# A change to a kernel

A Trainium2 kernel in raw Bass. Each change is traced through the code before it is run; then its result is given, and at the end why.

## The inputs

From the reference program:

~~~python
D_MODEL = 1024
BATCH = 1
SEQ = 256
DEPTH = 2
A_HEADS = 4
A_HEAD_DIM = 128
D_A = A_HEADS * A_HEAD_DIM
CHUNK = 128
B_GROUPS = 4
D_B = D_MODEL - D_A
B_CONV = 3
D_IN_AB = 2 * D_A + 3 * D_B
D_RNN = D_MODEL
LRU_HEADS = 8
LRU_HEAD_DIM = D_RNN // LRU_HEADS
C_CONV = 4
LRU_C = 8.0
N_GROUPS = 4
EXPERTS_PER_GROUP = 8
N_EXPERTS = N_GROUPS * EXPERTS_PER_GROUP
TOP_K = 2
D_EXPERT = 512
MOE_BLOCK = 128
N_EVEN = (DEPTH + 1) // 2
N_ODD = DEPTH // 2
EPS = 1e-6
POOL_WINDOWS = (2, 4, 8, 16)
POOL_GROUPS = len(POOL_WINDOWS)
POOL_GROUP_DIM = D_MODEL // 8
POOL_DIM = POOL_GROUPS * POOL_GROUP_DIM
POOL_WMAX = max(POOL_WINDOWS)
HEAD_DIM = 64
N_Q_HEADS = D_MODEL // 128
N_KV_HEADS = 2
GQA_GROUP = N_Q_HEADS // N_KV_HEADS
ATTN_DIM = N_Q_HEADS * HEAD_DIM
KV_DIM = N_KV_HEADS * HEAD_DIM
WINDOW = 128
BLOCK = 128
ROPE_THETA = 500000.0
ROT_DIM = HEAD_DIM // 4
N_BRANCHES = 2
IN_DIM = POOL_DIM + ATTN_DIM + 2 * KV_DIM + N_BRANCHES * D_MODEL
D_FF = 2816
def setup_inputs(seed=0):
    out = dict(first_inputs(seed))
    for name, value in second_inputs(seed + 1).items():
        if name != "x":
            out[name + "_2"] = value
    return out
def setup_inputs(seed=0):
    import zlib
    import numpy as np
    out = dict(_drawn_inputs(seed))
    spreads = {}
    factors = {'c_b_a': 8.0,
     'c_b_x': 5.849,
     'moe_b_rg': 4.089,
     'q_norm_2': 8.0,
     'k_norm_2': 8.0,
     'sinks_2': 46.118}
    for name, (base, spread) in spreads.items():
        noise = np.random.default_rng([zlib.crc32(name.encode()), seed]).standard_normal(out[name].shape)
        drawn = base * np.exp(spread * noise) if base else spread * noise
        out[name] = __import__('jax').numpy.asarray(drawn.astype(out[name].dtype))
    for name, factor in factors.items():
        out[name] = (out[name] * factor).astype(out[name].dtype)
    return out
~~~

## The kernel

This version passes the check below. Parts that the changes do not touch are left out, as marked.

~~~python
import numpy as np
import concourse.bass as bass
from concourse import mybir
from concourse.alu_op_type import AluOpType as ALU
F32 = mybir.dt.float32
I32 = mybir.dt.int32
BF16 = mybir.dt.bfloat16
F32R = mybir.dt.float32r
ACTF = mybir.ActivationFunctionType
X = mybir.AxisListType.X
P = 128
D = 1024
KD = D // P
T = 256
# ... lines 15 to 25 left out
D_FF = 2816
GF = 2
N_GRP = D_FF // P // GF
# ... lines 29 to 39 left out
EXP_F = KD * D_EXP
# ... lines 41 to 77 left out
def dense_chunks():
# ... lines 79 to 84 left out
    def rows(n, l, g):
        return lambda f: of_rows(f(n, l)[g * GF * P:(g + 1) * GF * P])
# ... lines 87 to 90 left out
    chunks = []
    chunks += [(("ab", j), wide("ab_w_in", 0, 2 * CHUNK, j), j > 0) for j in range(2)]
    chunks += [(("ab", 2 + j), cols("ab_w_in", 0, c * CHUNK), True) for j, c in enumerate((0, 1, 6, 7, 8, 9, 4, 5))]
    chunks += [(("ab", 10 + c), cols("ab_w_out", 0, c * CHUNK), True) for c in range(4)]
    chunks += [(("lru", c), cols("c_w_in", 0, (4 + c) * CHUNK), c > 0) for c in range(4)]
# ... lines 96 to 104 stand in the diff
                for kind, g in ffn_order:
                    piece = rows(w + "_down_2", l, g) if kind == "d" else cols(w + "_gu_2", l, g * CHUNK + (D_FF if kind == "u" else 0))
                    chunks.append(((s, kind, g), piece, (s, kind, g) != ("f10", "g", 0)))
                continue
            chunks += [((s, j), wide("w_in_2", l, 2 * CHUNK, j), True) for j in range(2)]
            chunks += [((s, 2 + j), cols("w_in_2", l, c * CHUNK), True) for j, c in enumerate([4, 0, 1] + list(range(5, 13)))]
# ... lines 111 to 119 left out
    def up(self, *event):
        self.n += self.step
        self.at[event] = self.n
        return self.sem
# ... lines 124 to 128 left out
    def wait_ge(self, signal, *event):
        value = signal.value(event)
        if self.seen.get(signal.name, 0) < value:
            self.seen[signal.name] = value
            self.e.wait_ge(signal.sem, value)
def build(nc, a, out, known):
    G, V, S, TE = nc.gpsimd, nc.vector, nc.scalar, nc.tensor
    PE, ACT, DVE, POOL, SP = (Waiting(e) for e in (nc.tensor, nc.scalar, nc.vector, nc.gpsimd, nc.sync))
    mm = nc.tensor.matmul
# ... lines 138 to 142 left out
    products = signal("products")
    rounded = signal("rounded")
    acted = signal("acted")
    remainder = signal("remainder")
    vec = signal("vec")
# ... lines 148 to 163 left out
    def place(name, n, dt=F32, at=None):
        if at is None:
            at = top[0]
            top[0] += (4 * n + 63) // 64 * 64
        return nc.alloc_sbuf_tensor_at(name, [P, n], dt, offset=at)[:, :], at
    def k_view(ap, n):
        return ap.rearrange("p (k n) -> p k n", n=n)
    consts, _ = place("consts", n_const)
    small, _ = place("small", n_small)
    xflat, _ = place("xT", KD * T)
    hflat, h_at = place("hT", KD * T)
    xT, hT = k_view(xflat, T), k_view(hflat, T)
    work, work_at = place("work", WORK_F)
    rinv, _ = place("rinv", T + 8)
    root_inverse, rinv, of_token = rinv, rinv[:, 0:T], rinv[:, T:T + TT]
    both = [place(n, KD)[0] for n in ("gain_both", "gain_squared")]
    most_tokens, _ = place("most_tokens", 2, I32)
    zeros, _ = place("zeros", 256, F32)
    zeros = nc.alloc_sbuf_tensor_at("zeros16", [P, 512], BF16, offset=_)[:, :]
    probe, _ = place("probe", 1)
    n_route = KD * (N_GROUPS + N_EXP)
    routers, _ = place("routers", 2 * n_route)
    w_route = [k_view(routers[:, l * n_route:(l + 1) * n_route], N_GROUPS + N_EXP) for l in range(2)]
    dense, dense_at = place("dense_ring", RING * RING_F)
    dense_ring = [dense[:, s * RING_F:(s + 1) * RING_F] for s in range(RING)]
    ring3, ring3_at = place("expert_ring_a", 3 * EXP_F)
    lent, lent_at = place("expert_ring_b", 3 * EXP_F)
    spare_place, spare_at = place("spare_place", EXP_F)
    assert top[0] <= nc.sbuf_top
    expert_ring = [m[:, s * EXP_F:(s + 1) * EXP_F] for m in (ring3, lent) for s in range(3)]
    extra = [dense[:, s * EXP_F:(s + 1) * EXP_F] for s in range(3)]
    further_places = [work[:, 0:EXP_F], spare_place]
    w_halves = [[place(f"w_{h}{i}", RING_F, F32R, where + 4 * j * RING_F)[0] for j, h in enumerate(("hi", "lo"))]
                for i, where in enumerate((lent_at, lent_at + 8 * RING_F, spare_at))]
# ... lines 198 to 205 stand in the diff
    again_done = {(l, tag): (nc.alloc_semaphore(f"pe_{tag}{l}"), nc.alloc_semaphore(f"act_{tag}{l}"),
                             nc.alloc_semaphore(f"dve_{tag}{l}"),
                             [nc.alloc_semaphore(f"matrix{s}_{tag}{l}") for s in range(RING)],
                             nc.alloc_semaphore(f"shift_{tag}{l}"))
                  for l in range(2) for tag in ("more", "rest")}
# ... lines 211 to 233 left out
    xs = k_view(wk(KD * P), P)
    y_slots = wk(D)
    silu_g, hid, hidT = ([wk(2 * P) for _ in range(2)] for _ in range(3))
# ... lines 237 to 239 left out
    lg = k_view(wk(TT * ROWS * PER_GROUP), ROWS * PER_GROUP)
    posm, gates, chosen = (k_view(wk(TT * N_EXP), N_EXP) for _ in range(3))
    one1 = k_view(wk(TT * ROWS * PER_GROUP), ROWS * PER_GROUP)
    rest_of, one2 = (k_view(m[:, 0:TT * ROWS * PER_GROUP], ROWS * PER_GROUP) for m in hid)
    gmx = k_view(wk(TT * 8), 8)
    col_of = [gmx[:, :, i:i + 1] for i in range(8)]
    row_max, row_max2, row_rank = (k_view(wk(TT * ROWS), ROWS) for _ in range(3))
# ... lines 247 to 253 left out
    square_sum, final_sum = work[:, NORM_F:NORM_F + 2 * T], work[:, NORM_F + 2 * T:NORM_F + 3 * T]
    root, mean_of = work[:, NORM_F + 3 * T:NORM_F + 4 * T + TT], final_sum
    rinv_squared = final_sum
    rinv_final = work[:, 4096:4096 + T]
    silu_f = [work[:, i * GF * T:(i + 1) * GF * T] for i in range(2)]
# ... lines 259 to 264 stand in the diff
    at[0] = 0
    heads = wk(2 * TT * U * HD, scratch)
    qk = of_tokens(heads)
    qkT = k_view(heads[:, TT * U * HD:], T)
    merged = heads[:, 0:KD * T].rearrange("p (k t) -> p k t", k=KD)
# ... lines 270 to 272 left out
    sig = k_view(wk(16 * T, scratch), T)
# ... lines 274 to 278 left out
    poolT = k_view(wk(4 * T), T)
    poolY, oT = ([k_view(m[:, j * 4 * T:(j + 1) * 4 * T], T) for j in range(2)]
                 for m in (place("poolY", 8 * T, F32R, ring3_at)[0], place("oT", 8 * T, F32R, h_at)[0]))
    v_tok = k_view(wk(TT * P), P)
# ... lines 283 to 285 left out
    y_halves = [k_view(place(f"y_{h}", KD * T, F32R, work_at + 4 * j * KD * T)[0], T) for j, h in enumerate(("hi", "lo"))]
# ... lines 287 to 292 left out
    place_of = {key: n % RING for n, key in enumerate(order)}
    halved = [key for key, _, split in chunks if split]
    early = [key for key in halved if key[0] in ("ab", "lru")]
    halves_of = {key: n % 2 for n, key in enumerate(early)} | {key: n % 3 for n, key in enumerate(halved[len(early):])}
    held_by, held_before = {}, {}
    for key in halved:
# ... lines 299 to 301 left out
    FIRST = {"ab": ("ab", 0), "lru": ("lru", 0), "f10": ("f10", "g", 0)}
# ... lines 303 to 307 left out
        return key[1] in ("d", "wp", "wa") or key[0] in AS_COLUMNS and key[1] in (0, 1)
# ... lines 309 to 321 left out
    before = dict(zip(STAGES, ["in"] + STAGES))
# ... lines 323 to 347 left out
        DVE.seen[vec.name] = vec.n
# ... lines 349 to 351 left out
    def pair(ap, q):
        return ap[:, 2 * q:2 * q + 2, :]
    whole_h = view(work, 0, KD)
    def two(b):
        return b.rearrange("p (f t) -> p f t", f=2)
# ... lines 357 to 359 left out
    def places(l):
# ... lines 361 to 371 left out
        last, after = {}, []
# ... lines 373 to 390 left out
    def pe_program(_):
        emptied = [()] * 8
        def claim(b, *by):
            if emptied[b]:
                PE.wait_ge(*emptied[b])
            emptied[b] = by
# ... lines 397 to 401 left out
        def triple(o, w, x, start, stop, **kw):
            mm(o, w[0], x[0], start=start, stop=False, **kw)
            mm(o, w[0], x[1], start=False, stop=False, **kw)
            return mm(o, w[1], x[0], start=False, stop=stop, **kw)
# ... lines 406 to 419 left out
        def tile_products(key, b, ready, x=h_halves, ks=range(KD), between=None):
            w = weights(key)
            for f in range(2):
                if f and between:
                    between()
                PE.wait_ge(remainder, key, f)
# ... lines 426 to 430 left out
        def split_products(key, b, s, between=None):
            w = weights(key)
            for f in range(2):
                if f and between:
                    between()
                PE.wait_ge(rounded, key, f)
                for k in range(KD):
                    PE.wait_ge(remainder, "h", s, k)
                    mm(bank[b + f], w[0][:, f, k, :], h_pairs[:, k, :], start=k == 0, stop=False)
                PE.wait_ge(remainder, key, f)
# ... lines 441 to 443 left out
        def token_products(key, b, s):
            w = weights(key)
            PE.wait_ge(remainder, key, 1)
            for tt in range(TT):
                for k in range(KD):
                    PE.wait_ge(remainder, "h", s, k)
# ... lines 450 to 453 left out
        def wide_products(key, b, s):
            w = [k_view(m, 2 * CHUNK) for m in w_halves[halves_of[key]]]
            for tt in range(TT):
                for k in range(KD // 2):
                    kd = key[1] * KD // 2 + k
                    PE.wait_ge(remainder, key, k // 2)
                    PE.wait_ge(remainder, "h", s, kd)
# ... lines 461 to 465 left out
        def project(s, first, ready, ks=range(KD), x=h_halves):
# ... lines 467 to 565 left out
        def whole_by_rows(key, b, ready, x):
            w = k_view(slot(key), CHUNK)
            PE.wait_ge(dense_loaded[place_of[key]], *key)
            for k in range(KD):
                PE.wait_ge(*ready(k))
                for f in range(2):
                    ins = mm(bank[b][:, f * T:(f + 1) * T], w[:, k, f * P:(f + 1) * P], x[:, k, :], start=k == f == 0, stop=False,
                             skip_group_check=True)
# ... lines 574 to 596 left out
        def moe(l):
# ... lines 598 to 613 left out
            mm(b7[:, 2 * N_EXP:3 * N_EXP], C("ones"), chosen[:, 1, :], start=False, stop=True).then_inc(
# ... lines 615 to 629 left out
        def gate_up(pr, m, matrix, ks=range(KD)):
# ... lines 631 to 659 left out
        def quad(l, qd):
# ... lines 661 to 670 left out
            for pr in range(2):
                claim(2 + pr, vec, "hid", l, qd, pr)
                for m in range(2):
# ... lines 674 to 681 left out
                    if 2 * qd + pr + m == 0:
                        gate_up(pr, m, matrix, range(KD // 2)).then_inc(products.up("gu", l, 0, 0, "half"), 1)
                        gate_up(pr, m, matrix, range(KD // 2, KD)).then_inc(products.up("gu", l, 0, 0), 1)
                        continue
                    gate_up(pr, m, matrix).then_inc(products.up("gu", l, 2 * qd + pr, m), 1)
                PE.wait_ge(vec, "hid", l, qd, pr)
                claim(4, vec, "hidT", l, qd, pr)
                transposes(4, hid[pr]).then_inc(products.up("hidT", l, qd, pr), 1)
# ... lines 690 to 701 left out
                down_pair(pr, matrix).then_inc(products.up("down", l, 2 * qd + pr), 1)
# ... lines 703 to 708 left out
        def last_up(l, pr):
# ... lines 710 to 714 left out
            ins.then_inc(products.up("gu", l, LAST_PAIR, 1), 1)
        def last_down(l, pr):
# ... lines 717 to 721 left out
            ins.then_inc(products.up("down", l, LAST_PAIR), 1)
# ... lines 723 to 728 left out
        def further(l, tag, passes):
            fp, fa, fv, fm, _ = again_done[l, tag]
            with TE.Fori(0, passes) as p:
                with TE.Fori(0, QUADS) as g:
# ... lines 733 to 739 left out
                    for pr in range(2):
# ... lines 741 to 745 left out
                        transposes(4, hid[pr]).then_inc(fp, 1)
# ... lines 747 to 750 left out
                    for q, b in enumerate((5, 0, 1, 4)):
# ... lines 752 to 754 left out
        def ffn(s):
            def gate_up_of(g):
                mean_in = ("g", 1) if s == "f10" else None
                for kind, b in GLU_BANK.items():
                    key = (s, kind[0], g)
                    for f in range(2):
                        claim(b + f, *((acted, "part") if key in AS_LOADED else (vec, "joined")), s, kind, g)
                    if key in AS_LOADED:
                        first_products(s, b)
                    else:
                        split_products(key, b, s, (lambda: square_mean(s, 7)) if key[1:] == mean_in else None)
# ... lines 766 to 795 stand in the diff
                b = 1 + j if j < 3 else 6 + j % 2
                if j < 2:
                    if j == 0:
                        claim(1, acted, "qkv", s, 0)
                        claim(2, acted, "qkv", s, 1)
# ... lines 801 to 803 left out
                elif j == 2:
                    claim(b, acted, "qkv", s, j)
                    token_products((s, j), b, s)
                else:
                    claim(b, vec, *(("u", s, j) if j < 5 else ("scaled", s, j)))
                    tile_products((s, j), b, h_of(s))
                if j == 7:
                    PE.wait_ge(vec, "rope", s)
                    for tt in range(TT):
                        for j0, j1 in ((0, 4), (4, 5)):
                            bq = 1 + 2 * tt + j0 // 4
                            claim(bq, acted, "qkT", s, tt, j0)
# ... lines 816 to 819 left out
                if j == 8:
                    PE.wait_ge(acted, "qkT", s, 1, 4)
                    for b in range(6):
                        claim(b, vec, "score", s, *((1, b) if b < 4 else (0, b - 4)))
                    for i in range(4):
                        for g in range(2):
                            r = slice(g * HD, (g + 1) * HD)
                            mm(bank[2 * g + i // 2][:, (i % 2) * 2 * P:(i % 2 + 1) * 2 * P], qkT[r, i, P:2 * P], qkT[r, 4, :],
                               start=True, stop=True)
                            ins = mm(bank[4 + g][:, i * P:(i + 1) * P], qkT[r, i, 0:P], qkT[r, 4, 0:P],
                                     start=True, stop=True)
                    ins.then_inc(products.up("scores", s), 1)
                if j == 10:
                    PE.wait_ge(dense_loaded[place_of[s, "pool_w"]], s, "pool_w")
                    wp = k_view(slot((s, "pool_w"))[:, 0:4 * P], P)
                    PE.wait_ge(pooled, "pool", s)
                    for b in range(2):
                        claim(b, remainder, "poolY", s, 2 * b + 1)
                    for g in range(4):
                        ins = mm(bank[g // 2][:, (g % 2) * T:(g % 2 + 1) * T], wp[:, g, :], poolT[:, g, :], start=True, stop=True)
                    ins.then_inc(products.up("poolY", s), 1)
            PE.wait_ge(remainder, "poolY", s, 3)
# ... lines 842 to 857 left out
            claim(4, remainder, "oT", s, 0)
            claim(5, remainder, "oT", s, 1)
            for j in range(4):
                for g in range(2):
# ... lines 862 to 864 left out
                    mm(o[:, 0:P], v[0], pT_of(0, h, 0), start=True, stop=True)
                    mm(o[:, P:2 * P], v[0], pT_of(1, h, 0), start=True, stop=False)
                    ins = mm(o[:, P:2 * P], v[1], pT_of(1, h, 1), start=False, stop=True)
# ... lines 868 to 870 left out
            PE.wait_ge(remainder, "oT", s, 1)
            for i in range(4):
                branch(s, 1, i)
            project(s, 13, lambda k: (remainder, "merged", s, k // 2), x=y_halves)
        def branch(s, br, i):
            name, x = (("wp", poolY), ("wa", oT))[br]
            c, q = divmod(i, 2)
            key = (s, name, c)
            PE.wait_ge(remainder, key, 1)
            w = [k_view(m, 512) for m in w_halves[halves_of[key]]]
            b = BRANCH_BANK[br][i]
            claim(b, vec, "merge", s, br, i)
            for f in range(2):
                for k in range(4):
                    ins = triple(bank[b][:, f * T:(f + 1) * T], [v[:, k, (2 * q + f) * P:(2 * q + f + 1) * P] for v in w],
# ... lines 886 to 891 left out
                lru()
        for l in range(2):
            ffn(f"f1{l}")
            mix(l)
            ffn(f"f2{l}")
    def used(key, f):
        if by_rows(key) and key[1] in (0, 1) or key[0][0] == "m" and key[1] == 2:
            return key, 1
        if key[1] == "d" and key[2] == N_GRP - 1:
            return key, "q", 3
        if key[1] in ("wp", "wa"):
            return "branch", key[0], int(key[1] == "wa"), 2 * key[2] + 1
        return key, f
    def act_program(_):
        probes = [0]
        def table(function):
# ... lines 908 to 911 left out
        def hi(key, halves=(0, 1)):
            ACT.wait_ge(dense_loaded[place_of[key]], *key)
            for f in halves:
                if held_before[key]:
                    ACT.wait_ge(products, *used(held_before[key], f))
                if key[0] in ("lru", "f10"):
                    where = ("b", halves_of[key]) if halves_of[key] < 2 else ("w", 1)
                    ACT.wait_ge(products, *last_of(0 if key[0] == "lru" else 1, *where))
                S.copy(half_of(key, f, 0), tile_of(slot(key), key, f)).then_inc(rounded.up(key, f), 1)
        def square_for_tokens(s, q):
# ... lines 922 to 924 left out
            S.activation(pair(squares_of_moe, q), pair(xT, q), ACTF.Square).then_inc(acted.up("sq", s, q), 1)
        def gained(s, q):
# ... lines 927 to 929 left out
            elif s == "f10":
                ACT.wait_ge(products, *last_of(1, "b", 2))
                ACT.wait_ge(vec, "gain_both")
            elif halves_free[s]:
                ACT.wait_ge(products, *halves_free[s])
            for k in (2 * q, 2 * q + 1):
                S.activation(h_halves[0][:, k, :], xT[:, k, :], ACTF.Copy, scale=GAIN[s][:, k:k + 1]).then_inc(
                    rounded.up("h", s, k), 1)
        def whole(s, ks=range(KD)):
            for k in ks:
                ACT.wait_ge(*x_event(s, k // 2))
                if s == "f10":
                    ACT.wait_ge(vec, "gain_both")
                S.activation(whole_h[:, k, :], xT[:, k, :], ACTF.Copy, scale=GAIN[s][:, k:k + 1]).then_inc(
                    acted.up("whole", s, k), 1)
        def squares(s):
            if s in hT_free:
                ACT.wait_ge(*hT_free[s])
            elif s != "ab":
                ACT.wait_ge(products, "ms", before[s])
            for q in range(4):
                S.activation(pair(hT, q), pair(xT, q), ACTF.Square).then_inc(acted.up("sq", s, q), 1)
# ... lines 952 to 955 left out
        def ab():
# ... lines 957 to 972 left out
            for j in range(2):
                hi(("ab", 4 + j))
                ACT.wait_ge(vec, "us", j)
                S.activation(pair(ab_y, j), pair(ab_y, j), ACTF.Gelu_apprx_tanh).then_inc(acted.up("u", j), 1)
            ACT.wait_ge(products, "wsT")
            S.copy(wsT.rearrange("p h t -> p (h t)"), bank[2]).then_inc(acted.up("wsT"), 1)
# ... lines 979 to 989 left out
            for q in range(4):
                ACT.wait_ge(products, ("ab", 9), 1)
                ACT.wait_ge(vec, *(("yb", q - 2) if q > 1 else ("ya", 2 * q + 1)))
                S.copy(pair(h_halves[0], q), pair(ab_y, q)).then_inc(rounded.up("y", q), 1)
# ... lines 994 to 1005 left out
        def lru():
# ... lines 1007 to 1053 left out
            for g in range(4):
                ACT.wait_ge(vec, "factor", g)
                S.activation(pair(hT, g), pair(hT, g), ACTF.Sqrt).then_inc(acted.up("root", g), 1)
            for j in range(4):
                ACT.wait_ge(vec, "scaled_gate", j)
                S.activation(pair(lru_gate, j), pair(lru_gate, j), ACTF.Gelu_apprx_tanh).then_inc(acted.up("gelu", j), 1)
            for g in range(4):
                ACT.wait_ge(vec, "gy", g)
                ACT.wait_ge(products, ("lru", 7), 1)
                S.copy(pair(h_halves[0], g), pair(lru_gate, g)).then_inc(rounded.up("gy", g), 1)
# ... lines 1064 to 1093 left out
        def quad(l, qd):
            ACT.wait_ge(products, "gather", l, qd, 0)
            if qd:
                ACT.wait_ge(products, "gu", l, 2 * qd - 1, 1)
            S.copy(xs[:, 0:4, :].rearrange("p k c -> p (k c)"), bank[0]).then_inc(acted.up("xs", l, qd), 1)
# ... lines 1099 to 1101 left out
            S.copy(spread, bank[5][:, 0:T]).then_inc(acted.up("spread", l, qd), 1)
            for pr in range(2):
                ACT.wait_ge(products, "gu", l, 2 * qd + pr, 1)
                if qd:
                    ACT.wait_ge(vec, "hid", l, qd - 1, pr)
                silu_of(pr).then_inc(acted.up("silu", l, qd, pr), 1)
            ACT.wait_ge(products, "down", l, 2 * qd + 1)
            S.copy(y_slots[:, 0:512], bank[6]).then_inc(acted.up("y", l, qd), 1)
# ... lines 1110 to 1115 left out
        def further(l, tag, passes):
            fp, fa, fv, _, _ = again_done[l, tag]
            with S.Fori(0, passes) as p:
                with S.Fori(0, QUADS) as g:
                    it = p * QUADS + g
                    S.wait_ge(fp, it * 10 + 1)
                    S.copy(xs[:, 0:4, :].rearrange("p k c -> p (k c)"), bank[0]).then_inc(fa, 1)
                    S.wait_ge(fp, it * 10 + 3)
                    S.copy(spread, bank[5][:, 0:T]).then_inc(fa, 1)
# ... lines 1125 to 1128 left out
                    S.copy(y_slots[:, 0:512], bank[6]).then_inc(fa, 1)
                    S.wait_ge(fv, it * 14 + 14)
        def ffn(s):
            if s == "f10":
                whole(s)
            hi((s, "u", 0))
            if s == "f10":
# ... lines 1136 to 1138 left out
            def part(kind, n):
                b = GLU_BANK[kind]
                ACT.wait_ge(products, (s, kind[0], n), 1)
                if (s, kind, n) == ("f10", "gate", 0):
                    ins = S.copy(silu_f[0], bank[b])
                else:
                    if n > (s == "f10" and kind == "gate"):
                        ACT.wait_ge(vec, "joined", s, kind, n - 1)
                    ins = S.copy(two(part_f[kind]), ps[:, b:b + 2, T:2 * T])
                ins.then_inc(acted.up("part", s, kind, n), 1)
            def silu(n):
                ACT.wait_ge(vec, "gate", s, n)
# ... lines 1151 to 1159 stand in the diff
            hi((s, "u", 1))
            part("up", 0)
# ... lines 1162 to 1180 stand in the diff
                for q in range(4):
                    gained(after, q)
                squares(after)
        def rms_final():
            ACT.wait_ge(vec, "mean_of")
# ... lines 1186 to 1208 left out
        def mix(l):
            s = f"m{l}"
            hi((s, 1))
            coming = [(s, j) for j in range(2, 13)] + [(s, "wp", 0), (s, "wp", 1)]
            for j in range(13):
                if j == 10:
                    for b in range(2):
# ... lines 1216 to 1219 left out
                        ins.then_inc(rounded.up("poolY", s, b), 1)
                if j not in (10, 11):
                    hi(coming[j])
# ... lines 1223 to 1251 left out
            for b in (0, 2, 4):
                ACT.wait_ge(products, "pT", s, b)
                S.copy(pT[:, 4 * b * P:4 * (b + 1) * P], bank[PT_BANK[b]]).then_inc(acted.up("pT", s, b), 1)
            hi((s, "wa", 0))
            for q in range(2):
                ACT.wait_ge(products, "oT", s)
                S.copy(oT[0][:, 2 * q:2 * q + 2, :], two(bank[4 + q])).then_inc(rounded.up("oT", s, q), 1)
            hi((s, "wa", 1))
            hi((s, 13))
            for q in range(4):
# ... lines 1262 to 1264 left out
                S.copy(pair(y_halves[0], q), pair(merged, q)).then_inc(rounded.up("merged", s, q), 1)
# ... lines 1266 to 1275 left out
    def dve_program(_):
        def lo(key, halves=(0, 1)):
            for f in halves:
                DVE.wait_ge(rounded, key, f)
                V.tensor_tensor(half_of(key, f, 1), tile_of(slot(key), key, f), half_of(key, f, 0).bitcast(F32),
                                ALU.subtract).then_inc(remainder.up(key, f), 1)
        def lo_pair(event, halves, src, q):
            DVE.wait_ge(rounded, *event)
            V.tensor_tensor(pair(halves[1], q), pair(src, q), pair(halves[0], q).bitcast(F32),
                            ALU.subtract).then_inc(remainder.up(*event), 1)
        def less(s, q):
            for k in (2 * q, 2 * q + 1):
                DVE.wait_ge(rounded, "h", s, k)
                DVE.wait_ge(*x_event(s, q))
                V.scalar_tensor_tensor(h_halves[1][:, k, :], xT[:, k, :], GAIN[s][:, k:k + 1], h_halves[0][:, k, :].bitcast(F32),
                                       ALU.mult, ALU.subtract).then_inc(remainder.up("h", s, k), 1)
# ... lines 1292 to 1304 left out
        def add_to_x(s, q, b, scale):
            if s == "f10":
                DVE.wait_ge(vec, "x_final", 2 * q + 1)
            xs_ = xflat[:, q * 2 * T:(q + 1) * 2 * T]
            V.scalar_tensor_tensor(xs_, bank[b], scale, xs_, ALU.mult, ALU.add).then_inc(vec.up("x", s, q), 1)
        def project(s, first, ahead, scale):
            for j in range(4):
# ... lines 1312 to 1317 left out
                else:
                    for k in (2 * j, 2 * j + 1):
                        DVE.wait_ge(vec, "x", s, j)
                        V.tensor_scalar(hT[:, k, :], xT[:, k, :], GAIN[after_of(s)][:, k:k + 1], None, ALU.mult).then_inc(
# ... lines 1322 to 1329 left out
        def ab():
# ... lines 1331 to 1344 left out
            for j, b in enumerate((3, 4)):
                DVE.wait_ge(products, ("ab", 2 + j), 1)
                V.tensor_tensor(pair(ab_y, j), two(bank[b]), over_tiles(rinv), ALU.mult).then_inc(vec.up("us", j), 1)
# ... lines 1348 to 1375 left out
            V.tensor_tensor(pair(ab_y, 2), two(bank[3]), pair(ab_acc, 0), ALU.mult).then_inc(vec.up("yb", 0), 1)
# ... lines 1377 to 1388 left out
            V.tensor_tensor(pair(ab_y, 3), two(bank[4]), pair(ab_acc, 1), ALU.mult).then_inc(vec.up("yb", 1), 1)
# ... lines 1390 to 1417 left out
        def lru():
# ... lines 1419 to 1439 left out
            def factors(g):
                DVE.wait_ge(acted, "tanh", g, 1)
                DVE.wait_ge(vec, "xr", 2 * g + 1)
                V.scalar_tensor_tensor(pair(lru_bx, g), pair(lru_bx, g), 1.0, pair(lru_xr, g), ALU.add, ALU.mult).then_inc(
                    vec.up("input", g), 1)
            def more_factors(g):
                DVE.wait_ge(acted, "ra", g)
                DVE.wait_ge(vec, "input", g)
                V.tensor_tensor(pair(lru_xr, g), pair(lru_ra, g), pair(lru_ra, g), ALU.mult).then_inc(
                    vec.up("ra_squared", g), 1)
                DVE.wait_ge(vec, "ra_squared", g)
                V.scalar_tensor_tensor(pair(hT, g), pair(lru_xr, g), 1.0, pair(hT, g), ALU.add, ALU.mult).then_inc(
                    vec.up("factor", g), 1)
            def gated(g):
                DVE.wait_ge(acted, "gelu", g)
                DVE.wait_ge(vec, "scan", 2 * g + 1)
                V.tensor_tensor(pair(lru_gate, g), pair(lru_gate, g), pair(lru_xr, g), ALU.mult).then_inc(vec.up("gy", g), 1)
            def scaled_gate(j):
                DVE.wait_ge(products, ("lru", 4 + j), 1)
                V.tensor_tensor(pair(lru_gate, j), two(bank[4 + j]), over_tiles(rinv), ALU.mult).then_inc(
# ... lines 1460 to 1582 left out
        def quad(l, qd):
# ... lines 1584 to 1597 left out
            if qd:
                DVE.wait_ge(products, "gu", l, 2 * qd - 1, 1)
            V.tensor_copy(xs[:, 4:8, :].rearrange("p k c -> p (k c)"), bank[1]).then_inc(vec.up("xs", l, qd), 1)
            for pr in range(2):
# ... lines 1602 to 1604 left out
                hid_of(pr).then_inc(vec.up("hid", l, qd, pr), 1)
                DVE.wait_ge(products, "hidT", l, qd, pr)
                if qd:
                    DVE.wait_ge(products, "down", l, 2 * (qd - 1) + pr)
                V.tensor_copy(hidT[pr], bank[4][:, 0:2 * P]).then_inc(vec.up("hidT", l, qd, pr), 1)
            DVE.wait_ge(products, "down", l, 2 * qd + 1)
# ... lines 1611 to 1657 left out
        def final_squares():
            DVE.wait_ge(vec, "gain_squared")
            for k in range(KD):
                DVE.wait_ge(acted, "sq", "f10", k // 2)
# ... lines 1662 to 1667 left out
        def mean_final():
            DVE.wait_ge(products, "ms", "f10")
            seq(V.tensor_scalar(rinv_final, bank[7][:, 0:T], EPS, EPS * EPS, ALU.mult, ALU.add))
            seq(V.tensor_tensor(mean_of, rinv_final, bank[7][:, T:2 * T], ALU.add), "mean_of")
        def scale_final():
            DVE.wait_ge(acted, "rms_final")
            seq(V.reciprocal(rinv, mean_of), "rinv", "f10")
        def x_final():
            DVE.wait_ge(acted, "rms", "f10")
            seq(V.reciprocal(rinv_final, root[:, 0:T]))
            for k in range(KD):
                V.scalar_tensor_tensor(xT[:, k, :], xT[:, k, :], FINAL[:, k:k + 1], rinv_final, ALU.mult, ALU.mult).then_inc(
                    vec.up("x_final", k), 1)
        def ffn(s):
            if s == "f10":
# ... lines 1683 to 1688 left out
            def joined(kind, n):
                b, to = GLU_BANK[kind], (silu_f if kind == "gate" else hid_f)[n % 2]
                if n >= 2:
                    DVE.wait_ge(vec, "hid", s, n - 2)
                    DVE.wait_ge(rounded, "hid", s, n - 2)
                    DVE.wait_ge(remainder, "hid", s, n - 2)
                DVE.wait_ge(acted, "part", s, kind, n)
                V.tensor_tensor(two(to), ps[:, b:b + 2, 0:T], two(part_f[kind]), ALU.add).then_inc(vec.up("joined", s, kind, n), 1)
            def scaled(kind, n):
                to = (silu_f if kind == "gate" else hid_f)[n % 2]
                DVE.wait_ge(*((acted, "part") if (s, kind, n) == ("f10", "gate", 0) else (vec, "joined")), s, kind, n)
                V.tensor_tensor(two(to), two(to), over_tiles(rinv), ALU.mult).then_inc(vec.up(kind, s, n), 1)
            def hidden(n):
                DVE.wait_ge(acted, "silu", s, n)
# ... lines 1703 to 1713 stand in the diff
            if s == "f10":
                final_squares()
                joined("up", 0)
                mean_final()
                lo((s, "u", 1), (0,))
# ... lines 1719 to 1721 left out
            else:
                joined("gate", 0)
                lo((s, "u", 1))
                joined("up", 0)
                reciprocal_later(s)
# ... lines 1727 to 1753 stand in the diff
                less(after, 3)
        def head_norm(s):
            l = int(s[1])
            qf, sf = qk.rearrange("p a u c -> p (a u) c"), sq.rearrange("p a u c -> p (a u) c")
            mf = ms.rearrange("p a u -> p (a u)")
# ... lines 1759 to 1772 left out
            for tt in range(TT):
                c, sn = (C(n)[:, tt * HALF_ROT:(tt + 1) * HALF_ROT].unsqueeze(1).to_broadcast([P, U, HALF_ROT])
                         for n in ("cos", "sin"))
                for i, (x, f) in enumerate(((x1, c), (x2, sn), (x2, c), (x1, sn))):
                    ins = V.tensor_tensor(rt[i][:, tt], x[:, tt], f, ALU.mult)
            seq(ins)
            for tt in range(TT):
                V.tensor_tensor(x1[:, tt], rt[0][:, tt], rt[1][:, tt], ALU.subtract)
# ... lines 1781 to 1818 left out
        def mix(l):
            s = f"m{l}"
            lo((s, 1))
            coming = [(s, j) for j in range(2, 13)] + [(s, "wp", 0), (s, "wp", 1)]
            heads_parts, past, own = head_norm(s), softmax(s, 1), softmax(s, 0)
            for j in range(13):
# ... lines 1825 to 1832 left out
                elif 3 <= j < 5:
# ... lines 1834 to 1836 left out
                    V.tensor_tensor(uT[:, 2 * (j - 3):2 * (j - 3) + 2, EDGE:], two(bank[b]), over_tiles(rinv), ALU.mult).then_inc(
                        vec.up("u", s, j), 1)
                elif j >= 5:
                    b, c = 6 + j % 2, 2 * (j - 5)
                    DVE.wait_ge(products, (s, j), 1)
                    V.tensor_tensor(sig[:, c:c + 2, :], two(bank[b]), over_tiles(rinv), ALU.mult).then_inc(
# ... lines 1843 to 1853 left out
                elif j == 10:
                    next(own)
                    for g in range(4):
                        DVE.wait_ge(rounded, "poolY", s, g // 2)
                        V.scalar_tensor_tensor(poolY[1][:, g, :], bank[g // 2][:, (g % 2) * T:(g % 2 + 1) * T],
                                               small_of("pool_scale_2", l * 4 + g, 1), poolY[0][:, g, :].bitcast(F32),
                                               ALU.mult, ALU.subtract).then_inc(remainder.up("poolY", s, g), 1)
# ... lines 1861 to 1869 left out
            for q in range(2):
                DVE.wait_ge(rounded, "oT", s, q)
                V.tensor_tensor(oT[1][:, 2 * q:2 * q + 2, :], two(bank[4 + q]), oT[0][:, 2 * q:2 * q + 2, :].bitcast(F32),
                                ALU.subtract).then_inc(remainder.up("oT", s, q), 1)
# ... lines 1874 to 1921 left out
    def sp_program(_):
# ... lines 1923 to 1931 left out
        def dense_load(n):
            key = order[n]
            if n >= RING:
                old = order[n - RING]
                if old in splits:
                    SP.wait_ge(remainder, old, 1)
# ... lines 1938 to 1959 left out
        def experts(l, first, last):
            for n in range(first, last):
                old = PLACES[l][1][n]
                if old == 0:
                    for i in range(2):
                        SP.wait_ge(products, "gu", l, 0, 0, *(() if i else ("half",)))
# ... lines 1966 to 2028 left out
        for l in range(2):
            last = order.index(("ab", 13) if l == 0 else ("lru", 11)) + 1
# ... lines 2031 to 2038 left out
            for i, both in enumerate(EXTRA[l]):
                for d in both:
                    old = [k for k in order[:last] if place_of[k] == d][-1]
                    SP.wait_ge(products if old in AS_LOADED else remainder, old, 1)
                experts(l, n, n + 1)
                n += 1
                if i == 0:
                    if l == 0:
                        SP.wait_ge(remainder, "y", 3)
                    else:
                        SP.wait_ge(remainder, "gy", 3)
# ... lines 2050 to 2117 left out
~~~

## The check

Each version is built for the chip and then run in the instruction-level simulator with its race detector on. The run must end, and the outputs must be finite and agree with the reference within bounds. A version can fail by a data race, a semaphore race, a deadlock, NaN or inf, wrong values, a read of memory that it has not written, or a refusal by the build. The simulator fills memory that was never written with NaN and refuses most reads of bytes that still belong to an earlier tile. The race detector takes semaphore waits and drains, with what follows from them, as order. Queue order serves between TensorE's matmuls and transposes, except in the row-tile case below; on another engine it does not order a compute instruction's write after an earlier compute instruction's read, whatever the distance. It also counts as data races, when nothing orders them, two engines on one PSUM bank and 32-partition quadrant, reads included; two matmuls from different row tiles of one tiling mode into one bank and quadrant; and two Pool instructions in which different Q7 cores both read or both write the same 16 partitions, the cores being counted from each operand's start partition. A wait on an engine's compute instruction covers its earlier compute instructions. Most reads of SBUF or PSUM bytes last written under another tensor's name are refused, padding included.

## Change 1, to the kernel above

~~~diff
--- before.py
+++ after.py
@@ -96,9 +96,7 @@
     chunks += [(("lru", n), heads_of(n, 0), False) for n in ("c_w_a", "c_w_x")]
     chunks += [(("lru", 4 + c), cols("c_w_in", 0, c * CHUNK), True) for c in range(4)]
     chunks += [(("lru", 8 + c), cols("c_w_out", 0, c * CHUNK), c >= 2) for c in range(4)]
-    ffn_order = [("g", 0), ("u", 0), ("g", 1), ("u", 1)]
-    for n in range(N_GRP):
-        ffn_order += [("d", n)] + ([("g", n + 2), ("u", n + 2)] if n + 2 < N_GRP else [])
+    ffn_order = [(kind, n) for n in range(N_GRP) for kind in "gu"] + [("d", n) for n in range(N_GRP)]
     for l in range(2):
         for s, w in ((f"f1{l}", "w_ffn1"), (f"m{l}", None), (f"f2{l}", "w_ffn2")):
             if w:
@@ -198,8 +196,7 @@
     h_both, _ = place("h_both", 2 * KD * T, F32R, lent_at + 16 * RING_F)
     h_pairs = k_view(h_both, 2 * T)
     h_halves = [h_pairs[:, :, j * T:(j + 1) * T] for j in range(2)]
-    hid_halves = [[place(f"hid_{h}{i}", GF * T, F32R, ring3_at + 4 * (2 * i + j) * GF * T)[0]
-                   for j, h in enumerate(("hi", "lo"))] for i in range(2)]
+    hid_pairs = k_view(place("hid_pairs", N_GRP * GF * 2 * T, F32R, ring3_at)[0], 2 * T)
     scratch, _ = place("scratch", SCRATCH_F, F32, ring3_at + 16 * GF * T)
     ps = nc.alloc_psum_tensor("ps", [P, 8, 512], F32)
     bank = [ps[:, b, :] for b in range(8)]
@@ -259,6 +256,13 @@
     hid_f = [work[:, (2 + i) * GF * T:(3 + i) * GF * T] for i in range(2)]
     part_f = {kind: work[:, (4 + i) * GF * T:(5 + i) * GF * T] for i, kind in enumerate(("gate", "up"))}
     GLU_BANK = {"gate": 0, "up": 2}
+    PAIR_BANK = ((1, 2), (0, 3), (4, 5), (6, 7))
+    def sums_of(q, j):
+        b0, b1 = PAIR_BANK[q]
+        return ps[:, b0:b1 + 1:b1 - b0, j * T:(j + 1) * T]
+    def coming(s, i):
+        n, kind = divmod(i, 2)
+        return (s, "gu"[kind], n) if n < N_GRP else (s, "d", i - 2 * N_GRP)
     U, L = N_HEADS, T + EDGE
     def of_tokens(m):
         return m[:, 0:TT * U * HD].rearrange("p (a u c) -> p a u c", a=TT, u=U)
@@ -766,30 +770,43 @@
                 if g == 0 and not mean_in:
                     square_mean(s, 7)
             def down(g):
-                key, x = (s, "d", g), hid_halves[g % 2]
+                key = (s, "d", g)
                 w = weights(key)
+                def joint(f, ks):
+                    PE.wait_ge(rounded, key, f)
+                    for k in ks:
+                        mm(bank[PAIR_BANK[k // 2][k % 2]], w[0][:, f, k, :], hid_pairs[:, g * GF + f, :], start=g == f == 0,
+                           stop=False, skip_group_check=True)
+                    PE.wait_ge(remainder, key, f)
+                    for k in ks:
+                        ins = mm(bank[PAIR_BANK[k // 2][k % 2]][:, 0:T], w[1][:, f, k, :], hid_pairs[:, g * GF + f, 0:T],
+                                 start=False, stop=False, skip_group_check=True)
+                    return ins
                 PE.wait_ge(remainder, "hid", s, g)
-                last = g == N_GRP - 1
-                steps = [(f, k) for f in range(GF) for k in range(KD)]
-                if last:
-                    steps = [(f, k) for q in range(4) for f in range(GF) for k in (2 * q, 2 * q + 1)]
+                if g == 0:
+                    for ks in (range(4, 8), range(0, 4)):
+                        for k in ks:
+                            claim(PAIR_BANK[k // 2][k % 2], vec, "x", s, k // 2)
+                        for f in range(GF):
+                            ins = joint(f, ks)
+                            if ks[0] == 0:
+                                ins.then_inc(products.up(key, f), 1)
+                elif g < N_GRP - 1:
+                    for f in range(GF):
+                        joint(f, range(KD)).then_inc(products.up(key, f), 1)
+                else:
                     PE.wait_ge(remainder, key, 1)
-                for n, (f, k) in enumerate(steps):
-                    PE.wait_ge(remainder, key, f)
-                    ins = triple(bank[4 + k // 2][:, (k % 2) * T:(k % 2 + 1) * T], [v[:, f, k, :] for v in w],
-                                 [h[:, f * T:(f + 1) * T] for h in x], g == f == k % 2 == 0, False, skip_group_check=True)
-                    if last and n % 4 == 3:
-                        ins.then_inc(products.up(key, "q", n // 4), 1)
-                    elif not last and k == KD - 1:
-                        ins.then_inc(products.up(key, f), 1)
-            gate_up_of(0)
-            for g in range(1, N_GRP):
+                    for q in range(4):
+                        for f in range(GF):
+                            for j, k in enumerate((2 * q, 2 * q + 1)):
+                                ins = triple(bank[PAIR_BANK[q][j]][:, 0:T], [v[:, f, k, :] for v in w],
+                                             [hid_pairs[:, g * GF + f, h * T:(h + 1) * T] for h in range(2)], False, False,
+                                             skip_group_check=True)
+                        ins.then_inc(products.up(key, "q", q), 1)
+            for g in range(N_GRP):
                 gate_up_of(g)
-                if g == 1:
-                    for q in range(4):
-                        claim(4 + q, vec, "x", s, q)
-                down(g - 1)
-            down(N_GRP - 1)
+            for g in range(N_GRP):
+                down(g)
         def mix(l):
             s = f"m{l}"
             for j in range(13):
@@ -1151,9 +1168,7 @@
                 S.activation(silu_f[n % 2], silu_f[n % 2], ACTF.Silu).then_inc(acted.up("silu", s, n), 1)
             def hid_hi(n):
                 ACT.wait_ge(vec, "hid", s, n)
-                if n >= 2:
-                    ACT.wait_ge(products, (s, "d", n - 2), 1)
-                S.copy(hid_halves[n % 2][0], hid_f[n % 2]).then_inc(rounded.up("hid", s, n), 1)
+                S.copy(hid_pairs[:, n * GF:(n + 1) * GF, 0:T], two(hid_f[n % 2])).then_inc(rounded.up("hid", s, n), 1)
             last = N_GRP - 1
             hi((s, "g", 1))
             part("gate", 0)
@@ -1162,19 +1177,18 @@
             if s == "f10":
                 rms_final()
             rms_later(s, 7)
-            hi((s, "d", 0))
+            hi((s, "g", 2))
             silu(0)
             hid_hi(0)
             for n in range(1, N_GRP):
-                if n > 1:
-                    hi((s, "d", n - 1))
                 part("gate", n)
-                hi((s, "d", n) if n == last else (s, "g", n + 1))
+                hi(coming(s, 2 * n + 3))
                 silu(n)
                 part("up", n)
-                if n < last:
-                    hi((s, "u", n + 1))
+                hi(coming(s, 2 * n + 4))
                 hid_hi(n)
+            for g in range(3, N_GRP):
+                hi((s, "d", g))
             if s != "f21":
                 after = STAGES[STAGES.index(s) + 1]
                 hi((after, 0) if after[0] == "m" else (after, "g", 0))
@@ -1703,11 +1717,11 @@
                 DVE.wait_ge(vec, "up", s, n)
                 V.tensor_tensor(hid_f[n % 2], silu_f[n % 2], hid_f[n % 2], ALU.mult).then_inc(vec.up("hid", s, n), 1)
                 if n == 0:
-                    lo((s, "d", 0), (0,))
+                    lo((s, "g", 2), (0,))
                 DVE.wait_ge(rounded, "hid", s, n)
                 DVE.wait_ge(vec, "hid", s, n)
-                V.tensor_tensor(hid_halves[n % 2][1], hid_f[n % 2], hid_halves[n % 2][0].bitcast(F32),
-                                ALU.subtract).then_inc(remainder.up("hid", s, n), 1)
+                of_n = hid_pairs[:, n * GF:(n + 1) * GF]
+                V.tensor_tensor(of_n[:, :, T:2 * T], two(hid_f[n % 2]), of_n[:, :, 0:T].bitcast(F32), ALU.subtract).then_inc(remainder.up("hid", s, n), 1)
             last = N_GRP - 1
             sum_squares(s)
             lo((s, "g", 1))
@@ -1727,27 +1741,33 @@
                 scaled("gate", 0)
             scaled("up", 0)
             hidden(0)
-            lo((s, "d", 0), (1,))
+            lo((s, "g", 2), (1,))
             for n in range(1, N_GRP):
-                if n > 1:
-                    lo((s, "d", n - 1))
                 joined("gate", n)
                 scaled("gate", n)
-                lo((s, "d", n) if n == last else (s, "g", n + 1))
+                lo(coming(s, 2 * n + 3))
                 joined("up", n)
                 scaled("up", n)
-                if n < last:
-                    lo((s, "u", n + 1))
+                lo(coming(s, 2 * n + 4))
                 hidden(n)
                 if s == "f10" and n == 1:
                     x_final()
+            for g in range(3, N_GRP):
+                lo((s, "d", g))
             key = (s, "d", last)
+            for q in range(4):
+                DVE.wait_ge(products, (s, "d", last - 1), 1)
+                if s == "f10":
+                    DVE.wait_ge(vec, "x_final", 2 * q + 1)
+                V.scalar_tensor_tensor(pair(xT, q), sums_of(q, 1), 0.5, pair(xT, q), ALU.mult, ALU.add).then_inc(
+                    vec.up("x_part", s, q), 1)
             if s != "f21":
                 after = STAGES[STAGES.index(s) + 1]
                 lo((after, 0) if after[0] == "m" else (after, "g", 0))
             for q in range(4):
                 DVE.wait_ge(products, key, "q", q)
-                add_to_x(s, q, 4 + q, 0.5)
+                DVE.wait_ge(vec, "x_part", s, q)
+                V.scalar_tensor_tensor(pair(xT, q), sums_of(q, 0), 0.5, pair(xT, q), ALU.mult, ALU.add).then_inc(vec.up("x", s, q), 1)
                 if s != "f21" and q:
                     less(after, q - 1)
             if s != "f21":
~~~

### Trace

1. The diff, hunk by hunk.
- Hunk 1: `ffn_order` becomes g0,u0,…,g10,u10,d0,…,d10 (N_GRP = 2816/128/2 = 11); ring slots and `halves_of` follow.
- Hunk 2: `hid_halves` gives way to `hid_pairs`, shape [128, 22, 512] F32R at `ring3_at`.
- Hunk 3: `PAIR_BANK`, `sums_of` (PSUM view, two banks), `coming`.
- Hunk 4: `down` writes all eight banks, one per k, 512 columns; claims move into `down(0)`; all `gate_up_of` run first.
- Hunk 5: `hid_hi` writes `hid_pairs`; the wait on ("d", n-2) is removed.
- Hunk 6: ScalarE `hi` order.
- Hunk 7: VectorE `hidden` writes the low half into `hid_pairs`.
- Hunk 8: VectorE `lo` order; new "x_part" reads of columns T:2T; final add reads columns 0:T.

2. Chunk order. The position i in `ffn_order` is 2n for g, 2n+1 for u, 22+n for d; `coming(s, i)` gives the same: i=5 → u2, i=22 → d0, i=24 → d2. ScalarE issues hi of u0, g1, u1, g2, then n=1: 5, 6; n=5: 13, 14; n=10: 23, 24; then d3..d10. VectorE issues lo g1, u1, g2, then the same pairs. For n=9: 21 (u10), 22 (d0). Every chunk from 1 to 32 appears once, in order, on both engines.

3. Deadlock over the three weight places? `hi(i)` waits on `products` for the chunk held before, i-3 under `n % 3`. At n=1, `hi(5)` needs g1 (i=2), already required by `part("gate", 1)`. `hi(6)` needs u1, required by `part("up", 1)`. At n=10, `hi(23)` needs g10 and `hi(24)` needs u10. `hi(d3)` needs (d0, f), raised in the second `ks` pass of `down(0)`, which needs remainder "hid" 0 and lo(d0), both earlier. On TensorE `claim` for gate n waits "joined" gate n-1, which VectorE issues before lo(2n+1); in "f10" the one for gate 1 waits acted "part" gate 0 instead. No cycle forms here. For "f10", g0 is unsplit, so u0, g1, u1 open the rotation; `hi(g2)` then needs u0, which TensorE produces before needing anything later.

4. Space of `hid_pairs`. 11·2·2·256 = 11264 words = 45056 bytes. `EXP_F = KD * D_EXP` with D_EXPERT 512 is 4096 words, so `ring3` holds 3·4096·4 = 49152 bytes; it fits and stops short of `lent`. It now overlaps `scratch` (from byte 16·2·256 = 8192) and `poolY` (bytes 0..8192). Is a live reader of these overrun? `hid_hi(n)` waits on vec "hid" of this stage, which follows the previous stage's `project`, itself after the reads of `scratch` and `poolY` by chains through "merged". In the other direction, `mix` writes `scratch` after products that need h of that stage, which needs "x", which waits on (d10, "q", q), after all `joint` reads in TensorE order. Several of the mix writers are in left-out lines; the printed chain holds.

5. Removed wait in `hid_hi`. Each n now has its own rows `n*GF:(n+1)*GF`, so no reuse within a stage. Across stages, (d10,"q",3) precedes "x", which precedes the next stage's "hid". Every element read by `joint` (both halves, 512 columns) is written under the name `hid_pairs` before `PE.wait_ge(remainder, "hid", s, g)` passes.

6. Claims in `down(0)`. First pass k=4..7: banks 4, 5, 6, 7. Bank 7 was claimed in `square_mean` (left out), and its readers finish at n=0. Second pass k=0..3: banks 1, 2, 0, 3. Banks 0, 1 wait on (vec, "joined", gate, 10), banks 2, 3 on (vec, "joined", up, 10). `joined` itself waits on acted "part", so the ScalarE read of those banks is covered too. New holders are (vec, "x", s, q), raised after both reads of pair q. These close.

7. Accumulation flags. `start=g == f == 0` is true once per bank, on a matmul writing all 512 columns. First pass: f=0 starts banks 4..7, f=1 accumulates; second pass likewise for 1, 2, 0, 3. One group per bank, so no start clears another group's bits. Arithmetic: columns 0:T gather w_hi·h_hi + w_lo·h_hi, columns T:2T gather w_hi·h_lo for g=0..9; for g=10 `triple` puts all three terms in 0:T. The sum of both halves is complete. `sums_of(0, j)` is `ps[:, 1:3:1]`, `sums_of(1, j)` is `ps[:, 0:4:3]` = banks 0, 3, matching k=2, 3. One PSUM input per VectorE instruction: legal.

8. `products.up(key, f)` in `down(0)`: raised only when `ks[0] == 0`, on the last matmul using w[·][:, f]; the Trainium skill, "PSUM — Partial Sum Buffer", states that matmuls start and complete in program order, so the first pass is covered. `used` still finds (d10, "q", 3).

9. The new "x_part" reads against `down(10)`. VectorE runs `lo((s, "d", g))` up to g=10, raising remainder (d10, 0) and (d10, 1), and then:
`DVE.wait_ge(products, (s, "d", last - 1), 1)` followed by four reads of `sums_of(q, 1)`, banks (1,2), (0,3), (4,5), (6,7), columns 256:512, all 128 partitions.
TensorE, after raising (d9, 1), enters `down(10)`. Its waits are `PE.wait_ge(remainder, "hid", s, g)` and `PE.wait_ge(remainder, key, 1)`. Both events are raised by VectorE instructions that come before the "x_part" loop. It then issues `triple(bank[PAIR_BANK[q][j]][:, 0:T], …)` for q=0..3, writing banks 1, 2, then 0, 3, and so on.
Is either access ordered after the other? Of `products`, the VectorE read waits only on d9, not on (d10, "q", q). TensorE has no wait on vec "x_part" and no `claim` in the last branch; the printed branch is complete. A path through `weights(key)` cannot be read, as it is left out, but "x_part" is a new event and appears only in the two VectorE lines. No later VectorE event is awaited either: the next one, lo of the following stage's first chunk, is not named in `down`. So the TensorE write to bank 1 columns 0:256 and the VectorE read of bank 1 columns 256:512 are unordered: the read is released by (d9, 1), and the write comes right after d9's matmuls on TensorE. The columns are disjoint, but the check counts two engines on one bank and quadrant, and the Trainium skill, "PSUM — Partial Sum Buffer", says a different address in the same bank and quadrant still collides. This occurs first in stage "f10", q=0, banks 1 and 2, and again in every ffn stage.

10. Remaining places. The second add waits on vec "x_part" q before rewriting `pair(xT, q)`, and on (d10,"q",q) before reading 0:T; TensorE is then on other banks. The "x_part" write to `xT` follows ScalarE's reads of `xT` in `gained` and `squares`, through the products that needed them. For "f10" it waits on "x_final" 2q+1, issued at n=1.

11. Weighing. Order, space, flags and values hold on the printed lines; no deadlock or build refusal was found. The one fault is step 9: an unordered TensorE write and VectorE read on the same PSUM bank and quadrant, present on every schedule as a missing order. The forecast is that the race detector reports it in the last `down` of "f10".

Verdict before the run: it fails with a data race (chance of passing: 5 in 100).

### Result

The version failed with a data race.

~~~text
PsumBankConflict: PSUM bank conflict (core 0): DVE READ(ps) and the earlier PE WRITE(ps) both use PSUM bank 1, partitions 0-31, and nothing orders them: the earlier instruction is PE instruction #5314 and engine DVE is only synchronized with PE instructions through #5305.
Prior Instruction I-7133 :  PE Matmult out=[dt.float32@ps_set+512:[[4096, 128], [1, 256]]] in=[dt.float32r@hid_pairs_73_set+10752:[[11264, 128], [1, 256]], dt.float32r@w_lo1_69_set+1024:[[2048, 128], [1, 128]]] start_tensor_calc=False stop_tensor_calc=False tile_size=(128, 128) tile_position=(0, 0) 
Current Instruction I-16859 : DVE TensorScalarPtr wait:S[products]>=386 out=[dt.float32@xT_51_set:[[2048, 128], [1, 512]]] in=[dt.float32@ps_set+768:[[4096, 128], [512, 2], [1, 256]], 0.5, dt.float32@xT_51_set:[[2048, 128], [1, 512]]] op0=AluOpType.mult reverse0=False op1=AluOpType.add reverse1=False apply_transpose=False is_tensor_scalar_addr=False is_scalar_tensor_tensor=True is_tensor_tensor_scan=False negate_second_output=False  update:S[vec]++1
~~~

## Trying a fix

Step 9 found it. `ps_set+768` with step 512 is `sums_of(0, 1)`, banks 1 and 2. `ps_set+512` with `hid_pairs` row 21 (10752/512) is `down(10)`, q=0, k=0, f=1. TensorE needs a wait on "x_part" q before pair q, which preserves the early half-add.

~~~diff
--- before.py
+++ after.py
@@ -798,4 +798,5 @@
                     PE.wait_ge(remainder, key, 1)
                     for q in range(4):
+                        PE.wait_ge(vec, "x_part", s, q)
                         for f in range(GF):
                             for j, k in enumerate((2 * q, 2 * q + 1)):
~~~

Each pair's last writes now follow VectorE's read of its two banks. No cycle arises: "x_part" needs only (d9, 1), earlier VectorE work and, in "f10", "x_final", all ahead of this wait. The second add already waits on (d10, "q", q). What remains is what the stop in "f10" could hide: `hid_pairs` overlaps `scratch`, some of whose writers, perhaps a once-written edge of `uT`, are left out. That risk is moderate. Chance of passing: 77 in 100.

The patched version passed the check.

The run confirms that the new wait closes the conflict and that what follows "f10" passes with it; the patched version was not run on a chip. The patch cures the fault. It gives up the overlap of `down(10)` on a pair with the "x_part" read of that same pair; reads of later pairs may still overlap. The forecast's risk over `scratch` guessed at left-out writers of `mix`, and the check met no fault there.

## Why change 1 failed

The deciding rule is the check's: two engines on one bank and quadrant need an order, whichever columns they touch. The Trainium skill, "PSUM — Partial Sum Buffer", agrees, so a chip on which the two accesses overlap in time can raise `PSUM_COLLISION` and read wrong data (not run). Before the change, VectorE read each sum bank once, in `add_to_x`, after (d10, "q", q), the last write there.

The trace in hindsight. Step 9 decided it, and it holds. The result settles its doubt that `weights(key)`, left out, might order the pair: it does not. The message does not name the stage; "f10" is likely. Step 4 rested on left-out writers in `mix` and took D_EXP as 512, step 6 on the left-out `square_mean`; the patched version keeps those lines and the overlap of `hid_pairs` with `scratch`, and passes.

To carry over. When a change adds an early read of a PSUM bank by another engine while matmuls into that bank and quadrant, in whatever columns, are still to come, look for waits that order the two engines: either the read follows the last matmul there, or it follows the matmuls before it and the later ones are ordered after the read.
